# A change to a kernel

A Trainium2 kernel in raw Bass. Each change is traced through the code before it is run; then its result is given, and at the end why.

## The inputs

From the reference program:

~~~python
D_MODEL = 1024
BATCH = 1
SEQ = 512
DEPTH = 1
GRID_W = 64
CTX_LEN = 256
MIX_WIDTH = D_MODEL
RWKV_WIDTH = MIX_WIDTH // 2
HEAD_SIZE = 64
RWKV_HEADS = RWKV_WIDTH // HEAD_SIZE
FNET_WIDTH = MIX_WIDTH - RWKV_WIDTH
FNET_GROUPS = 8
FNET_GROUP_W = FNET_WIDTH // FNET_GROUPS
DECAY_LORA = 64
ICLR_LORA = 64
GATE_LORA = 128
N_DIR = 2
SHIFT_WIDTH = 3 * RWKV_WIDTH + N_DIR * (DECAY_LORA + ICLR_LORA + GATE_LORA)
IN_WIDTH = SHIFT_WIDTH + FNET_WIDTH
N_EXPERTS = 32
TOP_K = 4
D_FF = D_MODEL
SWIGLU_LIMIT = 7.0
SWIGLU_ALPHA = 1.702
EXPERT_BLOCK = 128
DEEPNORM_ALPHA = (2.0 * DEPTH) ** 0.25
DEEPNORM_BETA = (8.0 * DEPTH) ** -0.25
LN_EPS = 1e-5
GN_EPS = 64e-5
DEPTH_2 = 2
HEAD_DIM = 64
Q_BLOCK = 128
ROPE_THETA = 10000.0
EPS = 1e-6
NSA_HEADS = 8
NSA_KV_GROUPS = 2
NSA_CMP_LEN = 32
NSA_CMP_STRIDE = 16
NSA_CMP_HIDDEN = 128
NSA_SEL_LEN = 64
NSA_SEL_TOPK = 16
NSA_WINDOW = 512
FORCE_SCORE = 1e9
NSA_WIDTH = NSA_HEADS * HEAD_DIM
NSA_KV_WIDTH = NSA_KV_GROUPS * HEAD_DIM
def setup_inputs(seed=0):
    out = dict(first_inputs(seed))
    for name, value in second_inputs(seed + 1).items():
        if name != "x":
            out[name + "_2"] = value
    return out
def setup_inputs(seed=0):
    import zlib
    import numpy as np
    out = dict(_drawn_inputs(seed))
    spreads = {}
    factors = {'c_ctx': 2.88,
     'b_ada': 3.591,
     'w2_decay': 8.0,
     'a0': 3.39,
     'a2_iclr': 3.948,
     'r_k': 7.457,
     'k_k': 5.135,
     'k_a': 5.708,
     'gn_g': 8.0,
     'gn_b': 8.0,
     'b_fno': 8.0,
     'b_router': 8.0,
     'b1': 8.0,
     'b2': 8.0,
     'norm_g_2': 3.075,
     'mem_norm_g_2': 8.0,
     'nsa_q_norm_2': 8.0,
     'nsa_k_norm_2': 8.0,
     'cmp_pe_k_2': 8.0,
     'cmp_pe_v_2': 4.24,
     'fox_q_norm_2': 8.0,
     'fox_k_norm_2': 8.0,
     'mem_q_norm_2': 8.0,
     'mem_k_norm_2': 8.0}
    for name, (base, spread) in spreads.items():
        noise = np.random.default_rng([zlib.crc32(name.encode()), seed]).standard_normal(out[name].shape)
        drawn = base * np.exp(spread * noise) if base else spread * noise
        out[name] = __import__('jax').numpy.asarray(drawn.astype(out[name].dtype))
    for name, factor in factors.items():
        out[name] = (out[name] * factor).astype(out[name].dtype)
    return out
~~~

## The kernel

This version passes the check below. Parts that the changes do not touch are left out, as marked.

~~~python
from contextlib import ExitStack, contextmanager
import numpy as np
import concourse.bass as bass
from concourse import mybir
F32 = mybir.dt.float32
F32R = mybir.dt.float32r
I32 = mybir.dt.int32
U32 = mybir.dt.uint32
ALU = mybir.AluOpType
ACT = mybir.ActivationFunctionType
AX_X = mybir.AxisListType.X
P = 128
D = 1024
KD = D // P
SEQ = 512
# ... lines 16 to 22 left out
HS = 64
SHIFT = 2048
FN = 512
E = 32
TOPK = 4
CH = 64
# ... lines 29 to 34 left out
LIMIT = 7.0
SW_ALPHA = 1.702
# ... lines 37 to 45 left out
RING = 20
LATE_SLOTS = 4
EARLY = 9
RING_AT = 229344 - RING * 8192
# ... lines 50 to 109 left out
        at, where, parts = 0, {}, []
# ... lines 111 to 127 left out
def stage(nc, *names):
    keep = ExitStack()
    sems = [keep.enter_context(nc.semaphore(f"{n}_{LEFT['turn']}")) for n in names]
    for s in LEFT["sems"]:
        nc.gpsimd.sem_clear(s)
    with nc.Block() as block:
        yield (block, *sems)
    LEFT["keep"].close()
    LEFT["keep"], LEFT["sems"], LEFT["turn"] = keep, sems, 1 - LEFT["turn"]
# ... lines 137 to 144 left out
    shape = list(ap.shape)
    shape[axis] = n
# ... lines 147 to 175 left out
def front(nc, A, ps, T, Q, ring, first_weights, H, spill):
    S = T["s"]
    nq = 4
    ada_names = [f"ada_in{i}" for i in range(len(ring))]
    with stage(nc, *ada_names, "lat_in", "ctx_in", "tab_in", "col_in", "ln_in", "c_in", "w_first", "sig_ready", "wide_ready", "prod", "part_out",
               "cols", "mapped", "sel_ready", "var_ready", "root_ready", "scaled", "turned", "turned_out", "normed", "spilled", "hi_done", "lo_done",
               "dve_step", "pool_step") as sems:
        block, ada_in = sems[0], sems[1:1 + len(ring)]
# ... lines 184 to 216 left out
        def _(act):
# ... lines 218 to 245 left out
            for v, k in jobs:
                act.activation(result(v, k, "hi"), rows_at(v, k), ACT.Identity, bias=Q["map"][:, k, v:v + 1],
                               scale=Q["map"][:, KD + k, v:v + 1]).then_inc(hi_done, 1)
# ... lines 249 to 285 left out
                dve.tensor_tensor(x[:, t, :], x[:, t, :], Q["bias"][:, :], ALU.add).then_inc(normed, 1)
# ... lines 287 to 300 left out
                dve.tensor_tensor(result(v, k, "lo"), h, result(v, k, "hi").bitcast(F32), ALU.subtract).then_inc(lo_done, 1)
# ... lines 302 to 356 left out
def project_in(nc, A, bank, T, H, ring, whi, wlo, F, rows_out, cleared):
# ... lines 358 to 360 left out
    with stage(nc, *names, "mu_in", "mu_ready", "lat", "ctx", "padded", "kept", "dve_step", "padded_used", "shift_done", "squashed", "w_hi", "w_lo",
               "wf_zeroed", "tab_in", "par_in", "mix_in") as sems:
        block, w_in = sems[0], sems[1:1 + nb]
        mu_in, mu_ready, lat, ctx, padded, kept, dve_step, padded_used, shift_done, squashed, w_hi, w_lo, wf_zeroed, tab_in, par_in, mix_in = sems[1 + nb:]
# ... lines 365 to 398 left out
        def _(pe):
            for j in range(tiles):
# ... lines 401 to 403 left out
                high, low = whi[j % 2], wlo[j // 2 % nb][:, :, (j % 2) * P:(j % 2) * P + P]
# ... lines 405 to 414 left out
        def _(act):
# ... lines 416 to 422 left out
            for j in range(tiles):
# ... lines 424 to 448 left out
                act.activation(T["mT"][:, j, SEQ:ALLT], bank[2 * (j % 2) + 1][:, 0:CTX], ACT.Copy,
                               scale=T["mu"][:, 1, j:j + 1]).then_inc(kept, 1)
# ... lines 451 to 492 left out
    for part in range(2):
# ... lines 494 to 496 left out
        mm = pe.matmul(ps[:, bank, m * 256:(m + 1) * 256], rows[:, k, m * P:(m + 1) * P], weights[:, k, :, :].rearrange("p s d -> p (s d)"),
                       start=(k == 0), stop=(k == KD - 1))
    return mm
def keep_head(sp, kvrows, made, l, c, kept):
    for part in range(2):
        sp.dma_start(kvrows[l, part].rearrange("(m p) (h d) -> p m h d", p=P, h=4)[:, :, c, :], made[:, :, part * P:(part + 1) * P]).then_inc(kept, 16)
def rwkv_prepare(nc, A, ps, T, W, c, memt, kvrows, kv1_in):
    S = T["s"]
# ... lines 505 to 508 left out
    with stage(nc, "low", "sig", "sq_in", "sumsq", "capped", "root", "inverse", "spread", "exp_in", "exps", "rk_ready", "rk_sum",
# ... lines 510 to 528 left out
        def _(pe):
            cut = slice(c * P, (c + 1) * P)
            def lower(d, i):
                lo, hi = HS * d, HS * d + HS
# ... lines 533 to 616 left out
        def _(dve):
            done = Chain(dve, dve_step)
            done(dve.tensor_scalar(W["kk"][:, :], k, par[:, 6:7], None, ALU.mult))
# ... lines 620 to 642 left out
                dve.scalar_tensor_tensor(out=W["arow"][:, d, 0:2 * TT, 1, :], in0=chunked[0], scalar=par[:, 4 + d:5 + d],
                                         in1=chunked[1], op0=ALU.mult, op1=ALU.mult).then_inc(rk_ready, 1)
            dve.wait_ge(spread, 1)
            done(dve.tensor_tensor(W["kk"][:, :], W["kk"][:, :], wide(1), ALU.mult))
            for d in range(2):
# ... lines 648 to 652 left out
                for c2 in range(2):
                    mine, place = slice(CH * c2, CH * c2 + CH), slice(CH * (1 - c2), CH * (1 - c2) + CH)
                    last = dve.scalar_tensor_tensor(out=ar[:, :, 0, place], in0=tiles(W["kk"][:, :])[:, :, mine], scalar=-1.0,
                                                    in1=tiles(W["e1"][:, d, :])[:, :, mine], op0=ALU.mult, op1=ALU.mult)
# ... lines 657 to 667 left out
        to = T["mT"][:, c + 4 * i, 0:256 * n].rearrange("p (k n) -> p k n", k=n)
# ... lines 669 to 674 left out
def rwkv_chunks(nc, A, ps, T, W, c, memt, kv0_in):
    S = T["s"]
# ... lines 677 to 683 left out
    halves = [slice(0, HS), slice(HS, P)]
# ... lines 685 to 698 left out
    with stage(nc, "eyes", "scores", "masked", "seeded", "turned", "moved", "y_begun", "x_begun", "akv", "akv_out",
# ... lines 700 to 702 left out
        y_prod, y_out, x_prod, x_out, t_prod, t_out = (by_group[i * nq:(i + 1) * nq] for i in range(6))
# ... lines 704 to 890 left out
        def _(dve):
# ... lines 892 to 916 left out
            def tail(g):
# ... lines 918 to 926 left out
                for c2 in range(2):
                    mine = slice(4 * g + c2, 4 * g + 4, 2)
# ... lines 929 to 944 left out
        at = (4 + 2 * c + q) * 512
        for half in range(2):
            sp.dma_start(W["ada"][2 * q + half], w[:, 4 * half:4 * half + 4, at:at + 512]).then_inc(ada_in, 16)
    at = (4 + 2 * c) * 512
    sp.dma_start(W["adab"][:, :], A["b_ada"][:, at:at + 1024]).then_inc(ada_in, 16)
def rwkv_close(nc, A, ps, T, W, c, memt, kvrows, kv0_in, kv1_in, ada_in, mods, mods_kept):
    S = T["s"]
    order = [[LATCH + i for i in range(NCH - LATCH)] + list(range(LATCH)),
             [NCH - 1 - i for i in range(NCH - LATCH)] + [LATCH - 1 - i for i in range(LATCH)]]
    halves = [slice(0, HS), slice(HS, P)]
    GATES, SEEN, HEADS, MODS, SUMS, TURNED = 2, 4, 6, 0, 2, 7
    with stage(nc, "zeroed", "moved0", "moved1", "state0", "state1", "seen", "based", "gates", "gate_kept", "shaped", "var_in", "root", "rw", "turned",
# ... lines 957 to 1001 left out
                pool.tensor_tensor(W["part"][0:1, q, :], W["part"][0:1, q, :], W["adab"][:, q * 512:(q + 1) * 512], ALU.add).then_inc(part_full, 1)
# ... lines 1003 to 1055 left out
        def _(act):
# ... lines 1057 to 1068 left out
            for q in range(2):
                act.wait_ge(ada_sum, q + 1)
                act.activation(W["modrow"][:, q * 512:(q + 1) * 512], ps[0:1, SUMS + q, :], ACT.Copy, bias=1.0 if c == 2 else 0.0).then_inc(mod_row, 1)
            act.wait_ge(turned, 1)
            act.activation(T["mixT"][:, c, :], ps[:, TURNED, :], ACT.Copy).then_inc(mixed, 1)
            act.wait_ge(mixed, 1)
        @block.vector
        def _(dve):
# ... lines 1077 to 1085 left out
            for h in range(2):
                mine = W["yr"][:, :, :, h * HS:(h + 1) * HS].rearrange("p t d s -> p (t d) s")
# ... lines 1088 to 1102 left out
def fourier(nc, A, ps, T, B, Y, memt):
    F = T["b"]
    halves = SEQ // 2
    with stage(nc, "folded", "folded_out", "chan", "chan_out", "pos", "pos_out", "mem_in", "mg_in", "mt", "mt_out", "mean_in", "root", "memt_kept",
# ... lines 1107 to 1118 left out
        def _(dve):
# ... lines 1120 to 1129 left out
            dve.tensor_scalar(T["memrs"][:, :], T["memrs"][:, :], 1.0 / D, RMS_EPS, ALU.mult, ALU.add).then_inc(mean_in, 1)
# ... lines 1131 to 1179 left out
        def _(act):
# ... lines 1181 to 1188 left out
            for j in range(4):
                act.wait_ge(pos, j + 1)
                act.activation(B["spec"][:, j, 0:halves], ps[:, 4 + j, 0:halves], ACT.Identity, bias=B["bf"][:, j:j + 1]).then_inc(pos_out, 1)
def mix_out(nc, A, ps, T, spill, H, K, N, kvrows, mods, mods_kept):
    S = T["s"]
    with stage(nc, "w_in0", "w_in1", "w_in2", "w_in3", "x_in", "gate_in", "mod_in", "row_hi", "row_lo", "hi_done", "lo_done", "prod", "dve_step", "pool_step",
               "kv_in", "kv_mean", "kv_root") as sems:
        block, w_in, (x_in, gate_in, mod_in, row_hi, row_lo, hi_done, lo_done, prod, dve_step, pool_step, kv_in, kv_mean, kv_root) = sems[0], sems[1:5], sems[5:]
# ... lines 1197 to 1200 left out
        def _(sp):
            for q in range(4):
                n, part = q // 2, q % 2
                sp.dma_start(K["raw"][q][:, :, :], w[:, 4 * part:4 * part + 4, n * 512:(n + 1) * 512]).then_inc(w_in[q], 16)
# ... lines 1205 to 1208 left out
            sp.dma_start(N["g1"][:, :], mods[0, 0:D].partition_broadcast(P)).then_inc(gate_in, 16)
            sp.dma_start(x[:, :, :], spill[:, 0:4096].rearrange("p (t d) -> p t d", t=TT)).then_inc(x_in, 16)
            sp.dma_start(N["gain"][:, :], A["ln1_g"].partition_broadcast(P)).then_inc(mod_in, 16)
            sp.dma_start(N["bias"][:, :], A["ln1_b"].partition_broadcast(P)).then_inc(mod_in, 16)
            sp.dma_start(N["shift"][:, :], mods[0, D:2 * D].partition_broadcast(P)).then_inc(mod_in, 16)
            sp.dma_start(N["scale"][:, :], mods[0, 2 * D:3 * D].partition_broadcast(P)).then_inc(mod_in, 16)
# ... lines 1215 to 1220 left out
            done(pool.tensor_tensor(N["scale"][:, :], N["scale"][:, :], N["gain"][:, :], ALU.mult))
        @block.tensor
        def _(pe):
            pe.wait_ge(row_lo, 4)
            for q in range(4):
                n, part = q // 2, q % 2
                pe.wait_ge(lo_done, q + 1)
                for m in range(TT):
                    o, at = ps[:, 4 * n + m, :], slice(m * P, (m + 1) * P)
                    for k in range(4):
                        kk = 4 * part + k
# ... lines 1232 to 1238 left out
        def _(act):
            for j in range(4):
                act.activation(H["hi"][:, 2 * j:2 * j + 2, :], T["mixT"][:, 2 * j:2 * j + 2, :], ACT.Copy).then_inc(row_hi, 1)
            for q in range(4):
                act.wait_ge(w_in[q], 16)
                act.activation(K["hi"][q][:, :, :], K["raw"][q][:, :, :], ACT.Copy).then_inc(hi_done, 1)
# ... lines 1245 to 1247 left out
        def _(dve):
            done = Chain(dve, dve_step)
            for j in range(4):
                at = slice(2 * j, 2 * j + 2)
                dve.wait_ge(row_hi, j + 1)
                dve.tensor_tensor(H["lo"][:, at, :], T["mixT"][:, at, :], H["hi"][:, at, :].bitcast(F32), ALU.subtract).then_inc(row_lo, 1)
            for q in range(4):
                dve.wait_ge(hi_done, q + 1)
                dve.tensor_tensor(K["lo"][q][:, :, :], K["raw"][q][:, :, :], K["hi"][q][:, :, :].bitcast(F32), ALU.subtract).then_inc(lo_done, 1)
# ... lines 1257 to 1269 left out
            for n in range(2):
                cut = slice(n * 512, (n + 1) * 512)
                for m in range(TT):
                    dve.wait_ge(prod, TT * n + m + 1)
                    done(dve.tensor_tensor(N["gated"][:, m % 2, :], ps[:, 4 * n + m, :], N["g1"][:, cut], ALU.mult))
                    done(dve.scalar_tensor_tensor(out=x[:, m, cut], in0=x[:, m, cut], scalar=ALPHA, in1=N["gated"][:, m % 2, :], op0=ALU.mult, op1=ALU.add))
                    done(dve.bn_stats(six[:, m, n, :], x[:, m, cut]))
def settle(nc, A, ps, T, R, M, N, spill, rows_in, raw_in, stored, kmt):
    S = T["s"]
    JK = TT * TOPK
# ... lines 1280 to 1298 stand in the diff
                sp.wait_ge(kept, t + 1)
                sp.dma_start(spill[:, t * D:(t + 1) * D], x[:, t, :]).then_inc(saved, 16)
            sp.wait_ge(saved, 16 * TT)
        @block.gpsimd
        def _(pool):
            done = Chain(pool, pool_step)
            done(pool.memset(M["none"][:, :], 0))
            done(pool.memset(M["yrow"][:, :], 0.0))
            pool.wait_ge(h_ready, TT)
            for t in range(TT):
# ... lines 1309 to 1318 stand in the diff
                pe.wait_ge(h_ready, t + 1)
                if t >= 2:
                    pe.wait_ge(ht_out, t - 1)
                for k in range(KD):
                    mm = pe.transpose(ps[:, 2 * (t % 2) + k // 4, (k % 4) * P:(k % 4) * P + P], h[:, t, k * P:(k + 1) * P], S("ident"))
                mm.then_inc(turned, 1)
            def logits(t):
                pe.wait_ge(ht_out, t + 1)
                o = ps[:, 4, t * E:(t + 1) * E]
# ... lines 1328 to 1353 left out
            for tt in range(TT):
                last = pe.matmul(ps[:, 5, P:P + E], S("ones"), R["sel"][:, tt, :], start=(tt == 0), stop=(tt == TT - 1))
            last.then_inc(rank, 1)
            pe.wait_ge(gated, 1)
            for tt in range(TT):
                last = pe.transpose(ps[0:E, 6, tt * P:(tt + 1) * P], R["gates"][:, tt, :], S("ident"))
            last.then_inc(gt_turned, 1)
            pe.wait_ge(listed, 1)
            for j in range(JK):
                for lanes in (slice(0, 64), slice(64, P)):
# ... lines 1364 to 1366 left out
        def _(act):
            act.wait_ge(var_ready, 1)
            act.activation(mv[:, :, 1], mv[:, :, 1], ACT.Sqrt).then_inc(root_ready, 1)
# ... lines 1370 to 1372 left out
            act.wait_ge(scaled, 1)
            for t in range(TT):
                act.activation(x[:, t, :], x[:, t, :], ACT.Identity, scale=mv[:, t, 1:2], bias=N["minus"][:, t:t + 1]).then_inc(normed, 1)
            for t in range(TT):
                act.wait_ge(turned, t + 1)
                act.activation(N["hT"][:, :, t * P:(t + 1) * P], ps[:, 2 * (t % 2):2 * (t % 2) + 2, :].rearrange("p b (k s) -> p (b k) s", s=P),
                               ACT.Copy).then_inc(ht_out, 1)
                act.dma_start(rows_in[t * P:(t + 1) * P, :], h[:, t, :]).then_inc(stored, 16)
# ... lines 1381 to 1388 stand in the diff
            act.activation(T["g4"][:, :, :], T["g4"][:, :, :], ACT.Exp).then_inc(e4, 1)
            act.wait_ge(gt_turned, 1)
            act.activation(T["gT"][:, :], ps[0:E, 6, :], ACT.Copy).then_inc(gt_out, 1)
            act.wait_ge(gt_out, 1)
            act.wait_ge(kt_saved, 16 * LAYERS)
        @block.vector
        def _(dve):
# ... lines 1396 to 1398 left out
            dve.tensor_scalar(mv[:, :, 1], mv[:, :, 1], LN_EPS, None, ALU.add).then_inc(var_ready, 1)
            dve.wait_ge(root_ready, 1)
            done(dve.reciprocal(mv[:, :, 1], mv[:, :, 1]))
            dve.scalar_tensor_tensor(out=N["minus"][:, :], in0=mv[:, :, 0], scalar=-1.0, in1=mv[:, :, 1], op0=ALU.mult, op1=ALU.mult).then_inc(scaled, 1)
            for t in range(TT):
                dve.wait_ge(normed, t + 1)
                dve.tensor_tensor(h[:, t, :], x[:, t, :], N["scale"][:, :], ALU.mult).then_inc(taken, 1)
                dve.wait_ge(taken, t + 1)
                dve.tensor_tensor(h[:, t, :], h[:, t, :], N["shift"][:, :], ALU.add).then_inc(h_ready, 1)
# ... lines 1408 to 1412 left out
            dve.tensor_tensor(T["g4"][:, :, :], R["m8"][:, :, 0:TOPK], bc(R["m8"][:, :, 0], 2, TOPK), ALU.subtract).then_inc(top, 1)
# ... lines 1414 to 1430 left out
            done(dve.tensor_tensor(R["part"][:, :, :], R["eq"][:, :, :], bc(g4, 2, E), ALU.mult))
# ... lines 1432 to 1453 left out
                done(dve.tensor_reduce(dst, R["part"][:, :, :], AX_X, ALU.add))
# ... lines 1455 to 1457 left out
            done(dve.tensor_copy(T["slot"][:, :], R["row"][:, :]))
# ... lines 1459 to 1467 left out
            done(dve.tensor_tensor(pairs, place, bc(S("iota")[:, 0:E], 1, E), ALU.mult))
# ... lines 1469 to 1471 left out
            done(dve.tensor_scalar(R["list"][:, :], ps[:, 7, 0:MAXB], 2.0, S("halves")[:, 64:65], ALU.mult, ALU.add))
def piece_source(A, e, s):
    w1 = A["w1"][0, e].rearrange("(k p) n -> p k n", p=P)
    w2 = A["w2"][0, e].rearrange("(k p) n -> p k n", p=P)
    if s < 8:
        return w1[:, 2 * (s % 4):2 * (s % 4) + 2, (s // 4) * D:(s // 4 + 1) * D]
    return w2[:, 2 * (s - 8):2 * (s - 8) + 2, :]
def experts(nc, A, ps, T, R, M, raw_in, stored, cleared, gathered, rows_in, rows_out):
    S = T["s"]
    NP, NS, EU = 12, RING, RING // int(np.gcd(RING, 12))
    HT = 64
# ... lines 1483 to 1491 stand in the diff
            return r, lambda top=MAXB - 1: eng.snap(r, min_val=first, max_val=top)
        def blocks_of(eng, e):
            return eng.value_load(R["nblki"][0:1, bass.ds(e, 1)], min_val=1, max_val=SEQ // HT)
        def expert_at(eng, e):
            return eng.value_load(R["order"][0:1, bass.ds(e, 1)], min_val=0, max_val=E - 1)
        @block.sync
        def _(sp):
            r, now = counter(sp, "sp_blocks")
            def reload(e, j, count):
                sp.reg_add(r, r, blocks_of(sp, e))
                w = now(MAXB)
                for s in range(count):
                    slot, ahead = (NP * j + s) % NS, NS + s
                    if s == 0 or ahead % NP == 0:
                        source = expert_at(sp, e + ahead // NP)
                    sp.wait_ge(used, w * NP + s + 1)
                    sp.dma_start(M["raw"][:, (slot + LATE_SLOTS) % RING, :, :], piece_source(A, source, ahead % NP)).then_inc(raw_in[slot], 16)
            sp.wait_ge(gathered, 16)
            for g in range(EARLY, NS):
                if g == NP:
                    source = expert_at(sp, 1)
                sp.dma_start(M["raw"][:, (g + LATE_SLOTS) % RING, :, :], piece_source(A, 0 if g < NP else source, g % NP)).then_inc(raw_in[g], 16)
            whole = (E * NP - NS) // NP // EU
            with sp.Fori(0, whole) as i:
                for j in range(EU):
                    reload(i * EU + j, j, NP)
            for e in range(whole * EU, E):
                left = E * NP - NS - NP * e
                if left > 0:
                    reload(e, e % EU, min(NP, left))
# ... lines 1522 to 1565 stand in the diff
                    w = now()
                    def piece(s):
                        slot, turn_no = (NP * j + s) % NS, (NP * j + s) // NS
                        pe.wait_ge(raw_in[slot], i * (16 * EU * NP // NS) + (16 * turn_no + 16))
                        for k in range(2):
                            kk = 2 * (s % 4) + k
                            for h in range(2):
                                part = slice(HT * h, HT * h + HT)
                                if s < 8:
# ... lines 1575 to 1581 stand in the diff
                        for i2 in range(2):
                            o, x = ps[:, ROWS_T, (2 * p + i2) * P:(2 * p + i2 + 1) * P], M["arow"][:, p, i2 * P:(i2 + 1) * P]
                            if p:
                                mm = pe.transpose(o, x, S("ident"))
                                continue
                            for part in (slice(0, HT), slice(HT, P)):
                                mm = pe.matmul(o[part, :], x[:, part], S("ident"), start=True, stop=True)
                        mm.then_inc(at, 1)
                    pe.wait_ge(x_out, w + 1)
# ... lines 1591 to 1596 left out
                    piece(6)
                    turn_act(0)
                    piece(7)
                    pe.wait_ge(y_out, w + 1)
                    pe.wait_ge(at_out, 2 * w + 1)
                    piece(8)
# ... lines 1603 to 1622 stand in the diff
            def write(at_row):
                for h in range(2):
                    act.dma_start(rows_out[bass.ds(at_row, HT), h * 512:(h + 1) * 512], M["yrow"][HT * h:HT * h + HT, :]).then_inc(written, 16)
            def rows_turned(w):
                act.wait_ge(turned, w + 2)
                act.activation(M["xT"][:, :, :].rearrange("p (b k) s -> p k b s", b=2), ps[:, TURNED, :].rearrange("p (k b s) -> p k b s", k=4, b=2), ACT.Copy).then_inc(x_out, 1)
            act.wait_ge(cleared, 64)
            write(0)
            rows_turned(0)
            with act.Fori(0, E) as e:
                with act.Fori(0, blocks_of(act, e)) as _:
# ... lines 1634 to 1640 stand in the diff
                        dst = M["aT"][:, 4 * p:4 * p + 4, :].rearrange("p (h i) s -> p i h s", h=2)
                        act.activation(dst, src, ACT.Copy).then_inc(at_out, 1)
                    sigmoid(0)
                    act_out(0)
                    sigmoid(1)
                    act_out(1)
                    rows_turned(w + 1)
                    act.wait_ge(written, w * 32 + 32)
                    act.wait_ge(used, w * NP + 2 * NP)
                    act.activation(M["yrow"][:, :], ps[:, OUT, :], ACT.Copy).then_inc(y_out, 1)
                    act.wait_ge(y_out, w + 2)
                    write(w * HT)
                    act.reg_add(r, r, 1)
            act.wait_ge(written, now(MAXB) * 32 + 32)
            act.activation(M["yrow"][:, 0:1], M["yrow"][:, 0:1], ACT.Copy)
        @block.vector
# ... lines 1657 to 1669 stand in the diff
                        dve.wait_ge(mixed, w * 4 + 2 * p + 2)
                        dve.wait_ge(sig, 2 * w + p + 1)
                        dve.tensor_tensor(M["arow"][:, p, :], li, M["arow"][:, p, :], ALU.mult).then_inc(acted, 1)
                    swiglu(0)
                    swiglu(1)
                    dve.reg_add(r, r, 1)
def combine(nc, A, ps, T, x, G, spill, rows, rows_out, mods):
    S = T["s"]
    with stage(nc, "x_in", "par_in", "b2_in", "weighed", "summed", "var_ready", "root_ready", "dve_step") as (
            block, x_in, par_in, b2_in, weighed, summed, var_ready, root_ready, dve_step):
        @block.sync
        def _(sp):
            sp.dma_start(G["b2"][:, :], A["b2"][0]).then_inc(b2_in, 16)
            sp.dma_start(G["gate"][:, :], mods[0, 3 * D:4 * D].partition_broadcast(P)).then_inc(par_in, 16)
            sp.dma_start(x[:, :, :], spill[:, 0:4096].rearrange("p (t d) -> p t d", t=TT)).then_inc(x_in, 16)
            sp.dma_start(G["gain"][:, :], A["ln2_g"][0].partition_broadcast(P)).then_inc(par_in, 16)
            sp.dma_start(G["bias"][:, :], A["ln2_b"][0].partition_broadcast(P)).then_inc(par_in, 16)
        @block.gpsimd
        def _(pool):
            for j in range(TT * TOPK):
                pool.indirect_dma_start(G["row"][:, j, :], None, rows_out, bass.IndirectOffsetOnAxis(ap=T["slot"][:, j:j + 1], axis=0)).then_inc(rows[j // TOPK], 16)
        @block.tensor
        def _(pe):
# ... lines 1693 to 1698 left out
            for tt in range(TT):
# ... lines 1700 to 1704 left out
                mm.then_inc(summed, 1)
# ... lines 1706 to 1708 left out
        def _(act):
            for t in range(TT):
                act.wait_ge(var_ready, t + 1)
                act.activation(mv[:, t, 1:2], mv[:, t, 1:2], ACT.Sqrt).then_inc(root_ready, 1)
        @block.vector
        def _(dve):
            done = Chain(dve, dve_step)
            def add_rows(t):
# ... lines 1717 to 1720 left out
                dve.wait_ge(summed, t + 1)
# ... lines 1722 to 1726 left out
                dve.tensor_scalar(mv[:, t, 1:2], mv[:, t, 1:2], LN_EPS, None, ALU.add).then_inc(var_ready, 1)
            def norm(t):
                dve.wait_ge(root_ready, t + 1)
# ... lines 1730 to 1732 left out
                done(dve.tensor_tensor(x[:, t, :], x[:, t, :], G["bias"][:, :], ALU.add))
# ... lines 1734 to 1740 left out
def project_z(nc, A, l, ps, T, L, x, X, ss, Z, silu, sg, sq, r, hi_t, lo_t, raw, hi, lo):
    S = T["s"]
# ... lines 1743 to 1752 left out
    normed = [(place[n][:, :, a:b].rearrange("p t (h s) -> p t h s", s=size), gains, size) for n, a, b, gains, size in (
        (0, 0, 512, [(0, 8, L["qg"][:, :])], HS), (1, 256, 512, [(0, 2, L["kg"][:, 1, :]), (2, 2, L["kg"][:, 2, :])], HS),
        (2, 0, 512, [(0, 8, L["fqg"][:, :])], HS), (3, 0, 512, [(0, 8, L["fkg"][:, :])], HS), (4, 0, 512, [(0, 4, L["mqg"][:, :])], P))]
    turned = [place[0].rearrange("p t (h s) -> p t h s", s=HS), place[1][:, :, 128:512].rearrange("p t (h s) -> p t h s", s=HS)]
    count = parts * len(pieces)
    landed = {q: 16 * sum(len(pieces[p // parts]) for p in range(q % nr, q + 1, nr)) for q in range(count)}
    with stage(nc, *[f"raw_in{i}" for i in range(nr)], "hi_done", "lo_done", "used", "prod", "prod_out", "sig", "silu_out", "mean_in", "root", "dve_step",
               "gain_in", "rest_in", "sums", "row_mean", "row_root", "h_ready", "h_turned", "row_hi", "row_lo") as sems:
        block, raw_in, rest = sems[0], sems[1:1 + nr], sems[1 + nr:]
        hi_done, lo_done, used, prod, prod_out, sig, silu_out, mean_in, root, dve_step = rest[:10]
        gain_in, rest_in, sums, row_mean, row_root, h_ready, h_turned, row_hi, row_lo = rest[10:]
# ... lines 1764 to 1766 left out
        def _(sp):
            sp.dma_start(X["ng"][:, :], A["norm_g_2"][l].partition_broadcast(P)).then_inc(gain_in, 16)
            for q in range(count):
# ... lines 1770 to 1776 left out
                for a, b in pieces[n]:
                    sp.dma_start(raw[q % nr][:, :, to:to + b - a], w[:, step * part:step * part + step, a:b]).then_inc(raw_in[q % nr], 16)
                    to += b - a
        @block.tensor
        def _(pe):
            for t in range(TT):
                pe.wait_ge(h_ready, t + 1)
# ... lines 1784 to 1786 left out
            for q in range(count):
                n, part = q // parts, q % parts
                pe.wait_ge(lo_done, q + 1)
                for m in range(4):
# ... lines 1791 to 1798 left out
                    for k in range(step):
                        kk = step * part + k
# ... lines 1801 to 1813 left out
                last.then_inc(used, 1)
# ... lines 1815 to 1817 left out
        def product_done(eng, n, m):
            if m < 3:
                eng.wait_ge(prod, n * 3 + m + 1)
            else:
                eng.wait_ge(used, (n + 1) * parts)
        @block.scalar
        def _(act):
            def high(q):
                act.wait_ge(raw_in[q % nr], landed[q])
                if q >= nh:
                    act.wait_ge(used, q - nh + 1)
# ... lines 1829 to 1835 left out
                act.activation(hi[q % nh][cut], raw[q % nr][cut], ACT.Copy).then_inc(hi_done, 1)
# ... lines 1837 to 1847 left out
            for q in range(count):
# ... lines 1849 to 1855 left out
                if q % parts == parts - 1:
                    for m in range(4):
# ... lines 1858 to 1862 left out
                        else:
# ... lines 1864 to 1866 left out
                            act.activation(sg[:, j % 2, :], ps[:, (n % 2) * 4 + m, :], ACT.Sigmoid).then_inc(sig, 1)
        @block.vector
        def _(dve):
# ... lines 1870 to 1878 left out
            def scaled(j):
# ... lines 1880 to 1953 left out
    S = T["s"]
# ... lines 1955 to 2061 left out
def attention(nc, ps, T, Z, units, outs, loads=()):
    S = T["s"]
    NB = 3
    with stage(nc, "scores", "top", "expd", "normed", "pt", "pt_out", "pv", "o_out", "dve_step", "loaded") as (
# ... lines 2066 to 2078 left out
        def _(pe):
            def score(i):
# ... lines 2081 to 2085 left out
                for e in range(len(jobs[0])):
                    for x in range(2):
                        a, b, lo, hi = jobs[x][e]
# ... lines 2089 to 2171 left out
                    dve.tensor_tensor(o["to"], o["from"], o["silu"], ALU.mult).then_inc(o_out, 1)
def turn_and_forget(nc, ps, bank, T, Z, L, groups):
    S = T["s"]
    F_BANK = 4
    with stage(nc, "turned", "evac_v", "evac_a", "eased", "sq", "logf", "cum", "blank", "cum_out", "low_out", "dve_step") as (
# ... lines 2177 to 2226 left out
        def _(dve):
# ... lines 2228 to 2247 left out
            for at, sign in rows:
                high = Z["cc"][0:8, sign, :].bitcast(F32)
# ... lines 2250 to 2257 left out
def finish(nc, A, ps, T, U, l, x, oT, raw, hi, lo):
# ... lines 2259 to 2267 left out
    with stage(nc, *[f"raw_in{i}" for i in range(nr)], "hi_done", "lo_done", "used", "gates", "branch", "sg", "mul", "o_hi", "o_lo", "summed",
               "u_turned", "u_hi", "u_lo", "out_used", "out_prod", "out_added", "dve_step") as sems:
        block, raw_in, rest = sems[0], sems[1:1 + nr], sems[1 + nr:]
        (hi_done, lo_done, used, gates, branch, sg, mul, o_hi, o_lo, summed, u_turned, u_hi, u_lo, out_used, out_prod, out_added, dve_step) = rest
# ... lines 2272 to 2296 left out
        def _(pe):
# ... lines 2298 to 2301 left out
            def merged(q, tt):
# ... lines 2303 to 2312 left out
                for k in range(4):
                    kk, at = base + k, slice(tt * P, (tt + 1) * P)
# ... lines 2315 to 2327 left out
            def out_piece(i):
# ... lines 2329 to 2331 left out
                for k, m in order:
                    kk, at = 4 * part + k, slice(m * P, (m + 1) * P)
# ... lines 2334 to 2363 left out
        def _(act):
            def high(q):
# ... lines 2366 to 2393 left out
        def _(dve):
# ... lines 2395 to 2404 left out
            def gated(q, tt):
# ... lines 2406 to 2417 left out
                else:
                    dve.tensor_tensor(u, u, U["tmp"][:, :], ALU.add).then_inc(summed, 1)
                    dve.wait_ge(summed, n * TT + tt + 1)
# ... lines 2421 to 2430 left out
            for i, c in enumerate(ORDER):
                dve.wait_ge(o_hi, i + 1)
                dve.tensor_tensor(U["ol"][:, c:c + 2, :], oT[:, c:c + 2, :], U["oh"][:, c:c + 2, :].bitcast(F32), ALU.subtract).then_inc(o_lo, 1)
# ... lines 2434 to 2460 left out
def split_ring(s, sb, tag, place, step, n):
    raw = [place[:, step * i:step * i + step, :] for i in range(12 // step)]
    hi = [sb(s, f"{tag}hi{i}", [P, step, 512], F32R) for i in range(n)]
    lo = [sb(s, f"{tag}lo{i}", [P, step, 512], F32R) for i in range(n)]
# ... lines 2465 to 2472 left out
def program(nc, A, out):
# ... lines 2474 to 2480 left out
    with ExitStack() as top:
        def sb(ctx, name, shape, dt=F32):
            return ctx.enter_context(nc.sbuf_tensor(name, shape, dt))
        top.enter_context(nc.allow_non_contiguous_dma(reason="vectors of a few thousand elements, channel by partition"))
        psum = top.enter_context(nc.psum_tensor("ps", [P, 8, 512], F32))
        ps = psum[:, :, :]
# ... lines 2487 to 2503 left out
        N = {"stats": sb(top, "stats1", [P, 96]), "minus": sb(top, "minus1", [P, TT])}
        at = RING_AT + (LATE_SLOTS + EARLY) * 8192
        for n, shape in {"kvr": [P, 2 * LAYERS, 512], "x1": [P, TT, D], "hT": [P, KD, SEQ], "gain": [P, D], "bias": [P, D], "scale": [P, D], "shift": [P, D]}.items():
            N[n] = nc.alloc_sbuf_tensor_at("mid_" + n, shape, F32, offset=at)
            at += 4 * int(np.prod(shape[1:]))
        with ExitStack() as mix:
# ... lines 2510 to 2513 left out
            with ExitStack() as mt:
# ... lines 2515 to 2523 left out
                with ExitStack() as ft:
# ... lines 2525 to 2533 left out
                    with ExitStack() as one:
# ... lines 2535 to 2541 left out
                        with ExitStack() as s:
                            Q = {n: sb(s, "fr_" + n, shape) for n, shape in {
# ... lines 2544 to 2567 left out
                with ExitStack() as s:
# ... lines 2569 to 2582 left out
                    for c in range(4):
# ... lines 2584 to 2588 left out
                        with ExitStack() as q:
                            for n, shape in {"m": [P, 3, 8, 256], "xy": [P, 3, 2, 512]}.items():
                                W[n] = sb(q, f"unit{c}_" + n, shape)
                            rwkv_chunks(nc, A, ps, T, W, c, memt, kv0_in)
                        with ExitStack() as q:
                            for n, shape in {"states": [P, 2, NCH, HS], "base": [P, 1024], "mean": [P, 16], "var": [P, 16], "big": [P, 1024],
                                             "gate": [P, 1024], "kvout0": [P, 2, 2 * P], "ada3": [P, 4, 512],
                                             "part": [P, 2, 512], "adab": [1, 1024]}.items():
# ... lines 2597 to 2599 left out
            with ExitStack() as s:
                H = {n: sb(s, "mix_" + n, [P, KD, SEQ], F32R) for n in ("hi", "lo")}
                raw_at = nc.sbuf_base
                K = {"raw": [sb(s, f"o_raw{i}", [P, 4, 512]) for i in range(4)],
                     "lo": [nc.alloc_sbuf_tensor_at(f"o_lo{i}", [P, 4, 512], F32R, offset=raw_at + 8192 * i) for i in range(4)],
                     "hi": [sb(s, f"o_hi{i}", [P, 4, 512], F32R) for i in range(4)]}
                for n, shape in {"g1": [P, D], "both": [P, D], "gated": [P, 2, 512], "mkg": [P, LAYERS, P], "kr": [P, 16]}.items():
                    N[n] = sb(s, "mo_" + n, shape)
                mix_out(nc, A, ps, T, spill, H, K, N, kvrows, mods, mods_kept)
        x = sb(top, "x", [P, TT, D])
        raw_in = [top.enter_context(nc.semaphore(f"raw_in{i}")) for i in range(RING)]
        stored = top.enter_context(nc.semaphore("rows_stored"))
        with ExitStack() as route:
            T["g4"] = sb(route, "g4", [P, TT, TOPK])
            T["slot"] = sb(route, "row_slot", [P, TT * TOPK], U32)
# ... lines 2615 to 2625 stand in the diff
                                     "where": [P, TT * TOPK, MAXB], "first": [P, E], "key": [P, E], "place": [P, E, E], "pairs": [P, E, E], "row": [P, TT * TOPK], "rank": [P, TT * TOPK], "blk": [P, TT * TOPK], "low": [P, TT * TOPK], "over": [P, E, 8], "nblk": [P, E],
                                     "who": [P, TT * TOPK, 64]}.items():
                        R[n] = sb(s, "rt_" + n, shape)
# ... lines 2629 to 2637 stand in the diff
                G = {n: sb(s, "c_" + n, shape) for n, shape in {"row": [P, TT * TOPK, D], "weight": [P, TT * TOPK, P], "gate": [P, D], "gain": [P, D], "bias": [P, D], "b2": [E, D],
                                                                "stats": [P, 96]}.items()}
                combine(nc, A, ps, T, x, G, spill, rows, rows_out, mods)
        T["mask"] = sb(top, "mask", [P, 2, P], F32R)
        T["headrow"] = sb(top, "headrow", [P, 8], F32R)
        with stage(nc, "copied") as (block, copied):
# ... lines 2644 to 2657 left out
def layer(nc, A, ps, bank, T, x, l, sb, kvrows, kmt):
    S = T["s"]
    ident = S("ident")
    with ExitStack() as lay:
        L = {n: sb(lay, "ly_" + n, shape) for n, shape in {
            "qg": [P, HS], "kg": [P, 3, HS], "fqg": [P, HS], "fkg": [P, HS], "mqg": [P, P], "fb": [P, 8]}.items()}
# ... lines 2664 to 2667 left out
        with ExitStack() as zs:
# ... lines 2669 to 2697 left out
            halves = [oT[:, 0:4, :].rearrange("p a b -> p (a b)").rearrange("p (l h) -> p l h", h=P), late[:, :].rearrange("p (l h) -> p l h", h=P)]
# ... lines 2699 to 2716 left out
            with ExitStack() as fox:
# ... lines 2718 to 2722 left out
                for c in range(4):
                    outs.append(result(c, 4 + c))
                    for i in range(TT):
                        n = (i + 1) * P
                        unit = {"n": n, "gate": None, "out": c, "joint": None, "lanes": []}
                        for side in range(2):
                            at, h = slice(HS * side, HS * side + HS), 2 * c + side
                            pick = T["headrow"][at, h:h + 1]
# ... lines 2731 to 2805 left out
~~~

## The check

Each version is built for the chip and then run in the instruction-level simulator with its race detector on. The run must end, and the outputs must be finite and agree with the reference within bounds. A version can fail by a data race, a semaphore race, a deadlock, NaN or inf, wrong values, a read of memory that it has not written, or a refusal by the build. The simulator fills memory that was never written with NaN and refuses most reads of bytes that still belong to an earlier tile.

## Change 1, to the kernel above

~~~diff
--- before.py
+++ after.py
@@ -1280,19 +1280,16 @@
     x, h = N["x1"], N["hrow"]
     mv = N["stats"][:, 0:2 * TT].rearrange("p (t s) -> p t s", s=2)
     six = N["stats"][:, 16:16 + 12 * TT].rearrange("p (t h s) -> p t h s", h=2, s=6)
-    with stage(nc, "b_in", "var_ready", "root_ready", "scaled", "normed", "taken", "h_ready", "kept", "saved", "turned", "ht_out", "high", "pool_step",
+    with stage(nc, "var_ready", "root_ready", "scaled", "normed", "taken", "h_ready", "kept", "saved", "turned", "ht_out", "pool_step",
                "in_", "logit", "logit_out", "top", "e4", "sel", "gated", "rank", "gt_turned", "gt_out", "listed", "list_prod", "dve_step",
                "kt", "kt_out", "kt_saved") as (
-            block, b_in, var_ready, root_ready, scaled, normed, taken, h_ready, kept, saved, turned, ht_out, high, pool_step,
+            block, var_ready, root_ready, scaled, normed, taken, h_ready, kept, saved, turned, ht_out, pool_step,
             in_, logit, logit_out, top, e4, sel, gated, rank, gt_turned, gt_out, listed, list_prod, dve_step,
             kt, kt_out, kt_saved):
         @block.sync
         def _(sp):
             sp.dma_start(R["wr"][:, :, :], A["w_router"][0].rearrange("(k p) e -> p k e", p=P)).then_inc(in_, 16)
             sp.dma_start(R["br"][:, :], A["b_router"]).then_inc(in_, 16)
-            b1 = A["b1"][0].rearrange("e (p h n) -> h e p n", p=2, h=2)
-            for i in range(4):
-                sp.dma_start(N["b1r"][E * i:E * i + E, :].rearrange("e (p n) -> e p n", p=2), b1[i // 2]).then_inc(b_in, 16)
             for g in range(EARLY):
                 sp.dma_start(M["raw"][:, (g + LATE_SLOTS) % RING, :, :], piece_source(A, g // 12, g % 12)).then_inc(raw_in[g], 16)
             for t in range(TT):
@@ -1309,10 +1306,6 @@
                 done(pool.tensor_tensor(x[:, t, :], x[:, t, :], N["gain"][:, :], ALU.mult))
                 pool.tensor_tensor(x[:, t, :], x[:, t, :], N["bias"][:, :], ALU.add).then_inc(kept, 1)
                 pool.wait_ge(kept, t + 1)
-            pool.wait_ge(high, 1)
-            for i in (1, 3):
-                lo = slice(E * i, E * i + E)
-                done(pool.tensor_tensor(M["b12"][lo, :], N["b1r"][lo, :], M["b12"][lo, :].bitcast(F32), ALU.subtract))
         @block.tensor
         def _(pe):
             def turn_rows(t):
@@ -1381,8 +1374,6 @@
             act.wait_ge(kt_out, 2 * LAYERS)
             for l in range(LAYERS):
                 act.dma_start(kmt[l].rearrange("p h t -> p (h t)"), N["kmT"][:, l * 1024:(l + 1) * 1024]).then_inc(kt_saved, 16)
-            act.wait_ge(b_in, 64)
-            act.activation(M["b12"][:, :], N["b1r"][:, :], ACT.Copy).then_inc(high, 1)
             act.wait_ge(logit, 1)
             act.activation(R["lg"][:, :, :], ps[:, 4, 0:TT * E].rearrange("p (t e) -> p t e", e=E), ACT.Copy).then_inc(logit_out, 1)
             act.wait_ge(top, 1)
@@ -1483,9 +1474,9 @@
     TURNED, ROWS_T = 4, 3
     WIDE = (0, 1)
     OUT = 2
-    with stage(nc, "used", "indexed", "picked", "bias_done", "turned", "x_out", "biased", "mixed", "sig", "acted", "at", "at_out",
+    with stage(nc, "used", "indexed", "bias_in", "spread", "turned", "x_out", "summed", "biased", "mixed", "sig", "acted", "at", "at_out",
                "y_out", "written") as (
-            block, used, indexed, picked, bias_done, turned, x_out, biased, mixed, sig, acted, at, at_out, y_out, written):
+            block, used, indexed, bias_in, spread, turned, x_out, summed, biased, mixed, sig, acted, at, at_out, y_out, written):
         def counter(eng, name, first=0):
             r = eng.alloc_register(name)
             eng.reg_mov(r, first)
@@ -1522,44 +1513,38 @@
         @block.gpsimd
         def _(pool):
             r, now = counter(pool, "pool_blocks")
+            pool.sem_inc(spread, 1)
             def gather(w):
                 pool.wait_ge(stored, 16 * TT)
                 pool.wait_ge(indexed, w + 1)
                 pool.indirect_dma_start(M["xrow"][:, :], None, rows_in.rearrange("t (h d) -> (t h) d", h=2), bass.IndirectOffsetOnAxis(ap=M["index"][:, :], axis=0)).then_inc(gathered, 16)
             with pool.Fori(0, E) as e:
                 mine = expert_at(pool, e)
+                pool.wait_ge(spread, e + 1)
+                first_bias = A["b1"][0, mine].rearrange("(p h n) -> h p n", p=2, h=2)
+                for part in range(2):
+                    pool.dma_start(M["biasrow"][32 * part:P:64, :].rearrange("h (p n) -> h p n", p=2), first_bias).then_inc(bias_in, 16)
                 with pool.Fori(0, blocks_of(pool, e)) as _:
                     w = now()
                     pool.wait_ge(turned, w + 1)
                     pool.tensor_tensor(M["index"][:, :], R["list"][:, bass.ds(w, 1)], M["none"][:, :], ALU.add).then_inc(indexed, 1)
                     gather(w)
-                    pool.wait_ge(bias_done, w + 1)
-                    pool.tensor_tensor(M["pick"][:, :], S("eye32")[:, bass.ds(mine, 1)].to_broadcast([P, P]), S("halves"),
-                                       ALU.mult).then_inc(picked, 1)
                     pool.reg_add(r, r, 1)
             w = now(MAXB)
             pool.wait_ge(turned, w + 1)
             pool.tensor_tensor(M["index"][:, :], R["list"][:, 0:1], M["none"][:, :], ALU.add).then_inc(indexed, 1)
             gather(w)
-            pool.wait_ge(bias_done, w + 1)
-            pool.tensor_tensor(M["pick"][:, :], S("eye32")[:, 0:1].to_broadcast([P, P]), S("halves"), ALU.mult).then_inc(picked, 1)
         @block.tensor
         def _(pe):
             r, now = counter(pe, "pe_blocks")
             pe.sem_inc(used, NP)
             pe.sem_inc(turned, 1)
-            pe.sem_inc(bias_done, 1)
             pe.sem_inc(y_out, 1)
             def turn_rows(w):
                 pe.wait_ge(gathered, w * 16 + 16)
                 for k in range(KD // 2):
                     mm = pe.transpose(ps[:, TURNED, k * P:(k + 1) * P], M["xrow"][:, k * P:(k + 1) * P], S("ident"))
                 mm.then_inc(turned, 1)
-            def bias(w):
-                pe.wait_ge(picked, w + 1)
-                for p in range(2):
-                    mm = pe.matmul(ps[:, WIDE[p], :], M["pick"][:, :], M["b12"][:, p * 512:(p + 1) * 512], start=True, stop=False)
-                mm.then_inc(bias_done, 1)
             def expert(i, j):
                 e = i * EU + j
                 with pe.Fori(0, blocks_of(pe, e)) as _:
@@ -1575,7 +1560,7 @@
                                     o, x = ps[part, WIDE[s // 4], :], M["xT"][:, kk, :]
                                 else:
                                     o, x = ps[part, OUT, :], M["aT"][:, kk, :]
-                                mm = pe.matmul(o, x, M["raw"][:, (slot + LATE_SLOTS) % RING, k, h * 512:(h + 1) * 512], start=(s >= 8 and kk == 0), stop=(kk == 7))
+                                mm = pe.matmul(o, x, M["raw"][:, (slot + LATE_SLOTS) % RING, k, h * 512:(h + 1) * 512], start=(kk == 0), stop=(kk == 7))
                         mm.then_inc(used, 1)
                     def turn_act(p):
                         pe.wait_ge(acted, 2 * w + p + 1)
@@ -1603,20 +1588,16 @@
                     piece(9)
                     turn_act(1)
                     turn_rows(w + 1)
-                    bias(w + 1)
                     pe.wait_ge(at_out, 2 * w + 2)
                     piece(10)
                     piece(11)
                     pe.reg_add(r, r, 1)
             turn_rows(0)
-            bias(0)
             with pe.Fori(0, E // EU) as i:
                 for j in range(EU):
                     expert(i, j)
             for j in range(E % EU):
                 expert(E // EU, j)
-            for p in range(2):
-                pe.matmul(ps[:, WIDE[p], :], M["pick"][:, :], M["b12"][:, p * 512:(p + 1) * 512], start=False, stop=True)
         @block.scalar
         def _(act):
             r, now = counter(act, "act_blocks")
@@ -1634,7 +1615,7 @@
                     w = now()
                     def sigmoid(p):
                         act.wait_ge(biased, 2 * w + p + 1)
-                        act.activation(M["arow"][:, p, :], M["gl"][:, p, 0, :], ACT.Sigmoid, scale=SW_ALPHA).then_inc(sig, 1)
+                        act.activation(M["arow"][:, p, :], M["gl"][:, p, 0:512:2], ACT.Sigmoid, scale=SW_ALPHA).then_inc(sig, 1)
                     def act_out(p):
                         act.wait_ge(at, 2 * w + p + 1)
                         src = ps[:, ROWS_T, 2 * p * P:2 * (p + 1) * P].rearrange("p (i h s) -> p i h s", i=2, h=2)
@@ -1657,13 +1638,18 @@
         def _(dve):
             r, now = counter(dve, "dve_blocks")
             with dve.Fori(0, E) as e:
+                dve.wait_ge(bias_in, e * 32 + 32)
+                dve.stream_shuffle(M["bias"][:, :], M["biasrow"][:, :], [0] * 32).then_inc(spread, 1)
+                dve.wait_ge(spread, e + 2)
                 with dve.Fori(0, blocks_of(dve, e)) as _:
                     w = now()
                     def swiglu(p):
                         dve.wait_ge(used, w * NP + NP + 4 * p + 4)
-                        gl, li = M["gl"][:, p, 0, :], M["gl"][:, p, 1, :]
-                        dve.tensor_scalar(gl, ps[:, WIDE[p], 0:511:2], LIMIT, None, ALU.min).then_inc(biased, 1)
-                        dve.tensor_scalar(li, ps[:, WIDE[p], 1:512:2], LIMIT, -LIMIT, ALU.min, ALU.max).then_inc(mixed, 1)
+                        u, gl, li = M["gl"][:, p, :], M["gl"][:, p, 0:512:2], M["gl"][:, p, 1:512:2]
+                        dve.tensor_tensor(u, ps[:, WIDE[p], :], M["bias"][:, p * 512:(p + 1) * 512], ALU.add).then_inc(summed, 1)
+                        dve.wait_ge(summed, 2 * w + p + 1)
+                        dve.tensor_scalar(gl, gl, LIMIT, None, ALU.min).then_inc(biased, 1)
+                        dve.tensor_scalar(li, li, LIMIT, -LIMIT, ALU.min, ALU.max).then_inc(mixed, 1)
                         dve.wait_ge(biased, 2 * w + p + 1)
                         dve.wait_ge(mixed, w * 4 + 2 * p + 1)
                         dve.scalar_tensor_tensor(out=li, in0=li, scalar=1.0, in1=gl, op0=ALU.add, op1=ALU.mult).then_inc(mixed, 1)
@@ -2615,11 +2601,10 @@
             T["gT"] = sb(route, "gT", [E, SEQ])
             with ExitStack() as moe:
                 R = {"nblki": sb(moe, "nblki", [P, E], I32), "order": sb(moe, "order", [P, E], I32), "list": sb(moe, "list", [P, MAXB], U32)}
-                M = {"raw": nc.alloc_sbuf_tensor_at("raw", [P, RING, 2, D], F32, offset=RING_AT), "b12": sb(moe, "ex_b12", [P, D], F32R),
+                M = {"raw": nc.alloc_sbuf_tensor_at("raw", [P, RING, 2, D], F32, offset=RING_AT), "bias": sb(moe, "ex_bias", [P, D]),
                      "none": sb(moe, "ex_none", [P, 1], U32), "yrow": sb(moe, "ex_yrow", [P, 512])}
                 with ExitStack() as s:
                     N["hrow"] = x
-                    N["b1r"] = sb(s, "b1r", [P, D])
                     N["kmT"] = sb(s, "st_kmT", [P, LAYERS * 1024])
                     for n, shape in {"wr": [P, KD, E], "br": [1, E], "lg": [P, TT, E], "m8": [P, TT, 8], "i4f": [P, TT, TOPK], "sum4": [P, TT],
                                      "sel": [P, TT, E], "gates": [P, TT, E], "eq": [P, TT * TOPK, E], "part": [P, TT * TOPK, E],
@@ -2629,9 +2614,9 @@
                     R["i8"] = sb(s, "rt_i8", [P, TT, 8], U32)
                     settle(nc, A, ps, T, R, M, N, spill, rows_in, raw_in, stored, kmt)
                 with ExitStack() as s:
-                    for n, shape in {"arow": [P, 2, 256], "gl": [P, 2, 2, 256], "xrow": [P, 512], "xT": [P, KD, 64], "aT": [P, KD, 64]}.items():
+                    for n, shape in {"arow": [P, 2, 256], "gl": [P, 2, 512], "xrow": [P, 512], "xT": [P, KD, 64], "aT": [P, KD, 64]}.items():
                         M[n] = sb(s, "ex_" + n, shape)
-                    M["pick"] = sb(s, "ex_pick", [P, P], F32R)
+                    M["biasrow"] = sb(s, "ex_biasrow", [P, D])
                     M["index"] = sb(s, "ex_index", [P, 1], U32)
                     experts(nc, A, ps, T, R, M, raw_in, stored, cleared, gathered, rows_in, rows_out)
             with ExitStack() as s:
~~~

### Trace

1. The diff, hunk by hunk.
- `settle` stage: semaphores `b_in` and `high` go, with the four `b1r` loads on SP.
- `settle` Pool: `pool.wait_ge(high, 1)` and the two subtracts into `M["b12"]` go.
- `settle` ACT: `act.wait_ge(b_in, 64)` and the copy into `b12` go.
- `experts` stage: `picked`, `bias_done` go; `bias_in`, `spread`, `summed` come.
- `experts` Pool: `sem_inc(spread, 1)`; per expert a wait on `spread` and two DMAs into `M["biasrow"][32 * part:P:64, :]`; the `pick` writes go.
- `experts` PE: `bias(w)` and the two closing matmuls go; `start=(kk == 0)` for every piece; banks `WIDE` = 0, 1 and `OUT` = 2.
- `experts` ACT: the sigmoid reads `M["gl"][:, p, 0:512:2]`.
- `experts` DVE: `stream_shuffle` from `biasrow` to `bias` per expert; a PSUM plus bias add into `gl`; clamps in place.
- Allocation: `bias` [P, D] replaces `b12`; `b1r` goes; `gl` is [P, 2, 512]; `biasrow` [P, D] replaces `pick`.

2. Removed blocks in `settle`. The waits that go are `high` and `b_in`; both guarded only `b1r` and `b12`, which no printed line names any longer. The Pool's last op is still followed by `pool.wait_ge(kept, t + 1)`.

3. Space. `gl` stays 1024 floats a partition. `biasrow` is 4096 bytes against 512 for `pick`: 3584 more in the `experts` scope, whose tiles are small. The `settle` scope shrinks by 4096 bytes.

4. The DMA into `biasrow`. Part 0 slices `0:128:64`, partitions 0 and 64; part 1 slices `32:128:64`, partitions 32 and 96. The source `b1[0, mine]` has 2048 elements, viewed as [h=2, p=2, n=512]; the destination is [2, 2, 512]. The partition step sits in dim 0. The Trainium skill, "DMA: Bandwidth & Descriptors", says the partition comes from dim 0 only and warns about later dims stepping partitions; the later dims here step 512 and 1 inside a 1024-element row. Both sides are fp32. The two DMAs write disjoint partitions.

5. Layout. The first matmul puts h at `part = slice(HT * h, HT * h + HT)` with weight columns `(s // 4) * D + h * 512`. So partition half h of bank p needs bias elements p·1024 + h·512 onward, which is `(p h n)`. Partitions 0 and 32 carry h = 0, partitions 64 and 96 carry h = 1. A mask of `[0] * 32` copies lane 0 of each group of 32 partitions across that group, so rows 0 to 63 of `bias` get h = 0 and rows 64 to 127 get h = 1. The values match.

6. `spread` and `bias_in`. The Pool seeds `spread` = 1. Expert 0: Pool passes `spread >= 1`, two DMAs, `bias_in` reaches 32; DVE waits 32, shuffles, `spread` = 2, waits 2. Expert 1: Pool waits 2, so the rewrite of `biasrow` follows the shuffle's completion; DVE waits 64. Expert 31: Pool waits 32, DVE waits 1024 and then 33. Could expert e + 1's DMAs fill expert e's count? They issue only after the shuffle of e, which follows the full count 32e + 32. Closed by `pool.wait_ge(spread, e + 1)`.

7. Rewrite of `bias`. The shuffle for e + 1 overwrites what the adds of expert e's last block read. Each add is followed by `dve.wait_ge(summed, 2 * w + p + 1)` on the same engine, so both have completed. First read of `bias` follows `dve.wait_ge(spread, e + 2)`.

8. Deadlock? The Pool reaches expert e + 1 after `gather(w)` of e's last block, which waits `turned >= w + 1` and `indexed`. It then needs the shuffle of e, which DVE issues before any block of e. PE's `turn_rows(w + 1)` needs the Pool's next gather, which sits behind that same wait and its own waits on `stored`, `turned` and `indexed`. No cycle forms.

9. PSUM groups. Pieces 0 and 4 have kk = 0 and now open banks 0 and 1. The h = 0 matmul writes partitions 0 to 63 and h = 1 writes 64 to 127. The Trainium skill, "PSUM — Partial Sum Buffer", states that the first-matmul flag clears bits only over the bank and quadrants written, so the two halves do not disturb each other. Each group ends at kk = 7, and the removed closing matmuls only closed the last `bias(w + 1)`.

10. Banks 0 and 1 against DVE. DVE reads bank p after `used >= 12w + 12 + 4p + 4`: block 0 gives 16 and 20, after pieces 3 and 7. PE rewrites them in block w + 1, after `turn_act(1)` waited `acted >= 2w + 2`, which follows both adds through `summed`. The add has one PSUM input and one SBUF input, both from partition 0.

11. `gl`. The add for block w + 1 overwrites `gl[:, p, :]`, which the sigmoid of w read; DVE waited `sig >= 2w + p + 1` in block w. DVE's own last read of `li` increments `acted`, which PE waits on before the pieces that raise `used`. The sigmoid waits `biased`, and its even columns are disjoint from the odd columns DVE then writes. `mixed` still rises twice per `swiglu`: waits 1, 2, 3, 4 in block 0. Closed.

12. Who writes `biasrow` before its first read? It is new, allocated as `sb(s, "ex_biasrow", [P, D])` in the scope opened after `settle`'s scope closed, so its bytes are unwritten or last belonged to tiles such as `kmT` or the `rt_` tiles. The only writers under that name are the two DMAs of step 4: partitions 0, 32, 64 and 96. No memset is added; the printed ones in `settle` cover `none` and `yrow`. The reader is `dve.stream_shuffle(M["bias"][:, :], M["biasrow"][:, :], [0] * 32)`, whose input operand is all 128 partitions by 1024 columns. The mask keeps four partitions for the output, but the operand names 124 more that nothing has written. The Trainium skill, "VectorE: DVE Perf Modes", describes the shuffle as a 32-way permute in front of the datapath, applied to data already read through the operand. The read happens at e = 0, once `bias_in` is 32.

13. Weighing. The semaphores, PSUM groups and values close in steps 5 to 11. The fault of step 12 holds on every schedule and is met at DVE's first instruction in `experts`. A build refusal of the 64-partition step on the DMA would come earlier, but no printed line shows one. The forecast is a refused read of `biasrow` partitions never written under that name.

Verdict before the run: it reads memory that it has not written, or goes out of bounds (chance of passing: 27 in 100).

### Result

The version read memory that it had not written, or went out of bounds.

~~~text
RuntimeError: Attempt to read data for sbuf tensor ex_biasrow (id: 227) accessed memory that's potentially conflicting with
  - rt_eq (line 2469, 
~~~

## Why change 1 failed

Another version passed the same check. Against the failing version:

~~~diff
--- before.py
+++ after.py
@@ -1474,9 +1474,9 @@
     TURNED, ROWS_T = 4, 3
     WIDE = (0, 1)
     OUT = 2
-    with stage(nc, "used", "indexed", "bias_in", "spread", "turned", "x_out", "summed", "biased", "mixed", "sig", "acted", "at", "at_out",
+    with stage(nc, "used", "indexed", "bias_in", "ready", "spread", "turned", "x_out", "summed", "biased", "mixed", "sig", "acted", "at", "at_out",
                "y_out", "written") as (
-            block, used, indexed, bias_in, spread, turned, x_out, summed, biased, mixed, sig, acted, at, at_out, y_out, written):
+            block, used, indexed, bias_in, ready, spread, turned, x_out, summed, biased, mixed, sig, acted, at, at_out, y_out, written):
         def counter(eng, name, first=0):
             r = eng.alloc_register(name)
             eng.reg_mov(r, first)
@@ -1513,7 +1513,6 @@
         @block.gpsimd
         def _(pool):
             r, now = counter(pool, "pool_blocks")
-            pool.sem_inc(spread, 1)
             def gather(w):
                 pool.wait_ge(stored, 16 * TT)
                 pool.wait_ge(indexed, w + 1)
@@ -1637,8 +1636,10 @@
         @block.vector
         def _(dve):
             r, now = counter(dve, "dve_blocks")
+            dve.memset(M["biasrow"][:, :], 0.0).then_inc(spread, 1)
             with dve.Fori(0, E) as e:
                 dve.wait_ge(bias_in, e * 32 + 32)
+                dve.memset(M["one"][:, :], 1.0).then_inc(ready, 1)
                 dve.stream_shuffle(M["bias"][:, :], M["biasrow"][:, :], [0] * 32).then_inc(spread, 1)
                 dve.wait_ge(spread, e + 2)
                 with dve.Fori(0, blocks_of(dve, e)) as _:
@@ -2617,6 +2618,7 @@
                     for n, shape in {"arow": [P, 2, 256], "gl": [P, 2, 512], "xrow": [P, 512], "xT": [P, KD, 64], "aT": [P, KD, 64]}.items():
                         M[n] = sb(s, "ex_" + n, shape)
                     M["biasrow"] = sb(s, "ex_biasrow", [P, D])
+                    M["one"] = sb(s, "ex_one", [P, 1])
                     M["index"] = sb(s, "ex_index", [P, 1], U32)
                     experts(nc, A, ps, T, R, M, raw_in, stored, cleared, gathered, rows_in, rows_out)
             with ExitStack() as s:
~~~

The reader is `dve.stream_shuffle(M["bias"][:, :], M["biasrow"][:, :], [0] * 32)`, whose input names all 128 partitions of `ex_biasrow`. The only writers under that name are the two DMAs into `M["biasrow"][32 * part:P:64, :]`, which fill partitions 0 and 64, then 32 and 96. The tile is allocated after the scope of `settle` closes, so the other 124 partitions hold old bytes; the message names `rt_eq` from that scope. The message names no instruction, but the shuffle is the only printed read of `biasrow`, first reached at e = 0 once `bias_in` is 32.

The deciding rule comes from the check and the message: a `stream_shuffle` whose input operand covers bytes still belonging to an earlier tile is refused, whatever the mask selects.

The repair adds `dve.memset(M["biasrow"][:, :], 0.0).then_inc(spread, 1)` and drops `pool.sem_inc(spread, 1)`. The memset now supplies the first count, so `pool.wait_ge(spread, e + 1)` holds the first DMAs until the whole tile is written, and the later counts stay the same. The diff also adds a one-column tile `M["one"]`, set by a memset that counts `ready` before each shuffle; it does not touch `biasrow`, and no printed line waits on `ready`. The zeros only satisfy the check, since the mask picks lane 0. A chip would likely be unharmed if the mask acts within each group of 32 partitions; it is not run.

The trace in hindsight. Step 12 decided it: four partitions written, 124 unwritten, all named by the shuffle's input. Step 12's guess at the earlier owner, "`kmT` or the `rt_` tiles", is borne out by the message, which names `rt_eq` and is cut off after it. Step 5 assumed that the mask copies lane 0 across each group of 32; the passing version keeps that mask and the same DMAs, which supports it in the simulator only. Step 3's "whose tiles are small" formed no total, and step 13 left a refusal of the 64-partition step open; the build accepted both. Step 10 leaned on left-out lines for where pieces 0 to 5 issue. The trace named no second fault.

To carry over. When a new tile is filled on only some partitions and then spread by `stream_shuffle`, compare the partitions written under its name with the whole input operand, not with the lanes the mask selects. A clearing write must be ordered before the first partial load.
